# Input-normalisation stage of the first superblock: PSUM bank tag and place of the rsqrt spread, scratch ring of the quarter builder, early weight lookahead

A Trainium2 kernel in Tile, reviewed for correctness before it was run.

## The reference

~~~python
import jax, jax.numpy as jnp
from jax import lax
import numpy as np
D_MODEL = 1024
BATCH = 1
SEQ = 2048
DEPTH = 1
CHUNK = 64
EXPAND = 2
E_A = EXPAND * D_MODEL // 2
E_B = EXPAND * D_MODEL // 2
A_GROUPS = 8
A_BLOCK = 128
B_GROUPS = 8
CONV_WIDTH = 31
PLE_DIM = 256
NORM_EPS = 1e-6
LN_EPS = 1e-5
N_IN = 3 * E_A + 3 * E_B + 2 * D_MODEL
SPLIT_IDX = [E_A, 2 * E_A, 3 * E_A, 3 * E_A + E_B, 3 * E_A + 2 * E_B,
             3 * E_A + 3 * E_B, 3 * E_A + 3 * E_B + D_MODEL]
kernel_name = "hybrid_gmlp_conformer_gated_trunk"
def _rmsnorm(x, g):
    xf = x.astype(jnp.float32)
    y = xf * lax.rsqrt(jnp.mean(xf * xf, axis=-1, keepdims=True) + NORM_EPS)
    return (y * g.astype(jnp.float32)).astype(x.dtype)
def _normalize(x):
    xf = x.astype(jnp.float32)
    mu = jnp.mean(xf, axis=-1, keepdims=True)
    var = jnp.mean(jnp.square(xf - mu), axis=-1, keepdims=True)
    return (xf - mu) * lax.rsqrt(var + LN_EPS)
def _chunk_causal_mask():
    c = jnp.arange(A_BLOCK) // CHUNK
    return c[:, None] >= c[None, :]
def _spatial_gating_branch(u, v, z, ln_g, ln_b, ws, bs):
    b_, s_, _ = v.shape
    v = (_normalize(v) * ln_g.astype(jnp.float32) + ln_b.astype(jnp.float32)).astype(u.dtype)
    ws = jnp.where(_chunk_causal_mask()[None], ws, jnp.zeros_like(ws))
    vb = v.reshape(b_, s_ // A_BLOCK, A_BLOCK, A_GROUPS, E_A // A_GROUPS)
    mixed = jnp.einsum('gij,bnjgc->bnigc', ws, vb) + bs.T[:, :, None]
    mixed = mixed.reshape(b_, s_, E_A)
    return u * mixed * jax.nn.silu(z)
def _conformer_conv_branch(a, a_gate, z, conv_w, conv_b, gn_g, gn_b):
    h = a * jax.nn.sigmoid(a_gate)
    h = lax.conv_general_dilated(
        h, conv_w[:, None, :].astype(h.dtype), window_strides=(1,),
        padding=[(CONV_WIDTH - 1, 0)], dimension_numbers=('NWC', 'WIO', 'NWC'),
        feature_group_count=E_B) + conv_b
    b_, s_, _ = h.shape
    hn = _normalize(h.reshape(b_, s_, B_GROUPS, E_B // B_GROUPS)).reshape(b_, s_, E_B)
    hn = (hn * gn_g.astype(jnp.float32) + gn_b.astype(jnp.float32)).astype(a.dtype)
    return jax.nn.silu(hn) * jax.nn.silu(z)
def setup_inputs(seed: int = 0) -> dict:
    key = jax.random.key(seed)
    ks = jax.random.split(key, 20)
    f32 = jnp.float32
    nrm = lambda k, shape, scale: jax.random.normal(k, shape, f32) * scale
    return {
        "x": nrm(ks[0], (BATCH, SEQ, D_MODEL), 1.0),
        "p": nrm(ks[1], (DEPTH, BATCH, SEQ, PLE_DIM), 1.0),
        "norm_g": 1.0 + nrm(ks[2], (DEPTH, D_MODEL), 0.05),
        "w_in": nrm(ks[3], (DEPTH, D_MODEL, N_IN), D_MODEL ** -0.5),
        "b_in": nrm(ks[4], (DEPTH, N_IN), 0.02),
        "a_ln_g": 1.0 + nrm(ks[5], (DEPTH, E_A), 0.05),
        "a_ln_b": nrm(ks[6], (DEPTH, E_A), 0.02),
        "a_ws": nrm(ks[7], (DEPTH, A_GROUPS, A_BLOCK, A_BLOCK), A_BLOCK ** -0.5),
        "a_bs": 1.0 + nrm(ks[8], (DEPTH, A_GROUPS, A_BLOCK), 0.1),
        "b_conv_w": nrm(ks[9], (DEPTH, CONV_WIDTH, E_B), CONV_WIDTH ** -0.5),
        "b_conv_b": nrm(ks[10], (DEPTH, E_B), 0.02),
        "b_gn_g": 1.0 + nrm(ks[11], (DEPTH, E_B), 0.05),
        "b_gn_b": nrm(ks[12], (DEPTH, E_B), 0.02),
        "w_pa": nrm(ks[13], (DEPTH, E_A, D_MODEL), E_A ** -0.5),
        "w_pb": nrm(ks[14], (DEPTH, E_B, D_MODEL), E_B ** -0.5),
        "w_out": nrm(ks[15], (DEPTH, D_MODEL, D_MODEL), D_MODEL ** -0.5),
        "ple_norm_g": 1.0 + nrm(ks[16], (DEPTH, D_MODEL), 0.05),
        "w_ple_gate": nrm(ks[17], (DEPTH, D_MODEL, D_MODEL), D_MODEL ** -0.5),
        "w_ple": nrm(ks[18], (DEPTH, PLE_DIM, D_MODEL), PLE_DIM ** -0.5),
        "final_g": 1.0 + nrm(ks[19], (D_MODEL,), 0.05),
    }
def reference(x, p, norm_g, w_in, b_in, a_ln_g, a_ln_b, a_ws, a_bs, b_conv_w, b_conv_b,
              b_gn_g, b_gn_b, w_pa, w_pb, w_out, ple_norm_g, w_ple_gate, w_ple, final_g):
    for i in range(DEPTH):
        h = _rmsnorm(x, norm_g[i])
        proj = jnp.einsum('bsd,dn->bsn', h, w_in[i]) + b_in[i]
        u, v, za, ab, ab_gate, zb, g_a, g_b = jnp.split(proj, SPLIT_IDX, axis=-1)
        y_a = _spatial_gating_branch(jax.nn.gelu(u), jax.nn.gelu(v), za,
                                     a_ln_g[i], a_ln_b[i], a_ws[i], a_bs[i])
        y_b = _conformer_conv_branch(ab, ab_gate, zb, b_conv_w[i], b_conv_b[i],
                                     b_gn_g[i], b_gn_b[i])
        merged = (jax.nn.sigmoid(g_a) * jnp.einsum('bse,ed->bsd', y_a, w_pa[i])
                  + jax.nn.sigmoid(g_b) * jnp.einsum('bse,ed->bsd', y_b, w_pb[i]))
        x = x + jnp.einsum('bsd,de->bse', merged, w_out[i])
        ple_gate = jax.nn.sigmoid(jnp.einsum('bsd,de->bse', _rmsnorm(x, ple_norm_g[i]), w_ple_gate[i]))
        x = x + ple_gate * jnp.einsum('bsk,kd->bsd', p[i], w_ple[i])
    return _rmsnorm(x, final_g)
_drawn_inputs = setup_inputs
def setup_inputs(seed=0):
    import zlib
    import numpy as np
    out = dict(_drawn_inputs(seed))
    spreads = {}
    factors = {'b_in': 5.833,
     'a_ln_g': 6.916,
     'a_ln_b': 31.952,
     'a_bs': 3.316,
     'b_conv_b': 8.0,
     'b_gn_g': 5.645,
     'b_gn_b': 26.707,
     'ple_norm_g': 25.757}
    for name, (base, spread) in spreads.items():
        noise = np.random.default_rng([zlib.crc32(name.encode()), seed]).standard_normal(out[name].shape)
        drawn = base * np.exp(spread * noise) if base else spread * noise
        out[name] = __import__('jax').numpy.asarray(drawn.astype(out[name].dtype))
    for name, factor in factors.items():
        out[name] = (out[name] * factor).astype(out[name].dtype)
    return out
~~~

## The kernel before

This version passed the check below.

Parts that the change does not touch are left out, as marked.

~~~python
from contextlib import ExitStack
import concourse.bass as bass
import concourse.tile as tile
from concourse import mybir
from concourse._compat import with_exitstack
F32 = mybir.dt.float32
F32R = mybir.dt.float32r
AF = mybir.ActivationFunctionType
ALU = mybir.AluOpType
PSUM = bass.MemoryType.PSUM
P = 128
S = 2048
D = 1024
KT = D // P
TAPS = 31
HALO = TAPS - 1
PLE_K = 2
T = 512
NB = S // T
NT = T // P
RMS_EPS = 1e-6
LN_EPS = 1e-5
LATENCY, SAME = 130.0, {"dve": 60.0, "act": 60.0}
TABLE, DMA_NS, DMA_RATE = 1283.0, 2000.0, 360.0
WINDOW, GRACE, SWITCH = 1500, 50.0, 100
W = 2 * T
NS = S // W
WARM = 12
AHEAD, PACE = 12.0, (0.35, 0.35, 0.2, 0.65, 0.5)
LAG = (600, 600, 600, 600, 1000)
EARLY = 24
BUFS = {"B": 28, "c": 2, "d": 4, "w": 7, "r": 4, "s": 4, "a": 7, "n": 4}
ORDER = "G0 A0 z0 A1 G1 a0 b0 A2 z1 G2 a1 b1 A3 z2 G3 a2 b2 z3 a3 b3".split()
ORDER = [(o[0], int(o[1])) for o in ORDER]
PARTS = ("T1", "B11", "B22", "B21", "T2", "T3", "T4")
ALL = slice(0, T)
class Plan:
# ... lines 38 to 45 left out
    def add(self, engine, ns, ins, out, *ins_, also=(), table=None):
        me, wait, tiles = len(self.ops), set(), set()
        aps = [(a, False) for a in ins_ if hasattr(a, "offset")] + [(a, True) for a in (out, *also)]
        for a, writes in aps:
# ... lines 50 to 69 left out
    def fix_order(self):
        ops, seq = self.ops, self.schedule()
        last = {}
        for i in seq:
            engine, many = ops[i][0], ops[i][2]
            for ins in many if isinstance(many, list) else [many]:
                if engine in last:
                    info = mybir.DependencyInfo(mybir.DependencyClass.NoSync, mybir.DependencyReason.DATA)
                    self.tc.add_manual_dep(ins.ins, last[engine], info, reason="plan")
                last[engine] = ins.ins.name
    def schedule(self):
        ops, rank = self.ops, self.rank
        n = len(ops)
        by_rank = sorted(range(n), key=lambda i: rank[i])
        users = [[] for _ in range(n)]
        left = [len(op[3]) for op in ops]
        for i, op in enumerate(ops):
            for p in op[3]:
# ... lines 88 to 105 left out
        def slot(i):
            at = 0.0
            for t in ops[i][4]:
                if t in begun:
# ... lines 110 to 115 left out
                if k >= bufs:
                    if len(freed[tag]) <= k - bufs:
                        return None
                    at = max(at, sorted(freed[tag])[k - bufs])
            return at
        while len(order) < n:
            while gone[by_rank[oldest]]:
                oldest += 1
            best = None
            for e, c in cand.items():
                picks = []
                for i in c:
                    if rank[i] > rank[by_rank[oldest]] + WINDOW:
                        continue
                    at = slot(i)
                    if at is not None:
                        picks.append((max(free[e], ready[i], at), i))
                if not picks:
                    continue
                t0 = min(picks)[0]
                near = [(t, i) for t, i in picks if t <= t0 + GRACE]
                start, i = min(near, key=lambda p: rank[p[1]] + (0 if ops[p[1]][5] in (None, table) else SWITCH))
                if best is None or start < best[0]:
                    best = (start, e, i)
            start, e, i = best
            ns = ops[i][1]
            if ops[i][5] not in (None, table) or isinstance(ops[i][2], list) and len(ops[i][2]) > 1:
                table = ops[i][5]
                ns += TABLE
# ... lines 145 to 164 left out
class Sup:
    def __init__(self, s):
        self.s = s
        self.tok = slice(s * W, (s + 1) * W)
        self.at, self.raw, self.bv = {}, None, {}
        self.gu, self.sz, self.sg, self.hc = {}, {}, {}, {}
class Block:
# ... lines 172 to 178 left out
):
    nc = tc.nc
    pe = nc.tensor
    cst = ctx.enter_context(tc.tile_pool(name="cst", bufs=1))
    sb = ctx.enter_context(tc.tile_pool(name="sb", bufs=1))
    psp = ctx.enter_context(tc.tile_pool(name="psp", bufs=1, space=PSUM))
    far = ctx.enter_context(tc.tile_pool(name="far", bufs=1, space=bass.MemoryType.DRAM))
# ... lines 186 to 191 left out
    def ts(out, a, s0, s1, op0, op1=ALU.bypass):
        ins = nc.vector.tensor_scalar(out, a, s0, s1, op0, op1)
        plan.add("dve", out.free_size() / (0.96 if a.space == PSUM or out.free_size() < 256 else 1.92) + 170, ins, out, a, s0, s1)
    def ac(out, a, func, **kw):
        both = func == AF.Ln
        load = [nc.scalar.preload_act_table_set("natural_log_exp_and_others")] if both else []
        ins = nc.scalar.copy(out, a) if func == AF.Copy and not kw else nc.scalar.activation(out, a, func, **kw)
        table = None if func in (AF.Copy, AF.Identity, AF.Square) else AF.Ln if func == AF.Exp else func
        ns = out.free_size() / 1.2 + (163 if a.space == PSUM else 195) + 97 * sum(not isinstance(v, float) for v in kw.values())
# ... lines 201 to 213 left out
    def ring(tag, shape, dt=F32):
        return sb.tile([P, *shape], dt, name=tag, tag=tag, bufs=BUFS[tag])
    def work(dt=F32):
        return ring("a", [T], dt)
    class Tiles(list):
        pass
    def slots(n, dt=F32R):
        four = [[ring("B", [2, T], dt) for _ in range(n)] for _ in range(KT // 2)]
        out = []
        for i in range(n):
# ... lines 224 to 226 left out
    def psum(tag="ps", bufs=6):
        return psp.tile([P, T], F32, name=tag, tag=tag, bufs=bufs)
    def dram(name, shape):
        t = far.tile([P, *shape], F32, name=name, tag=name)
        plan.far.add(t.name if hasattr(t, "name") else t[:].name)
        return t
    zero = work(F32R)
    memset(words(zero), 0.0)
    for _ in range(WARM):
        ps = psum()
        mm(ps, zero[:, :P], zero, True, True)
    eps = cst.tile([P, 2], F32, name="eps")
    memset(eps[:, 0:1], RMS_EPS)
    memset(eps[:, 1:2], LN_EPS)
    vec = cst.tile([P, 8, KT], F32, name="vec")
    g_x, g_aln, b_aln, b_cv, g_gn, b_gn, g_pl, g_fi = (vec[:, i, :] for i in range(8))
    half = cst.tile([P, 3, KT], F32, name="half")
    con = cst.tile([P, 2, P], F32, name="con")
    ident, o1024 = con[:, 0, :], con[:, 1, :]
    conr = cst.tile([P, 2, P], F32R, name="conr")
    centre, o128 = conr[:, 0, :], conr[:, 1, :]
    bi = cst.tile([P, 64], F32, name="bi")
    ws = cst.tile([P, KT, P], F32, name="ws")
    bt = cst.tile([P, KT, P], F32, name="bt")
    cw = cst.tile([P, KT, TAPS], F32, name="cw")
    shapes = {"xs": [3, 2 * NT], "bst": [2 * NT, 2, 6], "mv": [2 * NT, 2], "vs": [3, 2 * NT]}
    small = {k: cst.tile([P, *v], F32, name=k) for k, v in shapes.items()}
# ... lines 254 to 260 left out
    def load_more_constants():
        con2 = work()[:, : 2 * P].rearrange("p (c i) -> p c i", i=P)
        dma(con2, consts[:, 2:4, :])
        ac(conr, con2, AF.Copy)
        dma(bi, b_in)
        dma(cw, conv_w)
        none = work()[:, : KT * HALO].rearrange("p (g i) -> p g i", i=HALO)
        memset(none, 0.0)
        dma(glu[:, :, :HALO], none)
    def setup_mixer():
        dma(ws, wsT)
        dma(bt, bs.partition_broadcast(P))
        memset(ws[64:128, :, 0:64], 0.0)
        for c in range(2):
            ps = psum()
            mm(ps, o1024, ws[:, 4 * c : 4 * c + 4, :], True, True)
            pv = ps.rearrange("p (g i) -> p g i", i=P)
            for j in range(4):
                g = 4 * c + j
# ... lines 280 to 282 left out
    part_a = dram("part_a", [KT, S])
    glu = dram("glu", [KT, HALO + S])
    far_of = [{k: dram(f"{k}{s}", [KT, W]) for k in ("V", "ya", "yb", "ga", "gb", "zb")} for s in range(NS)]
    for k in ("ya", "yb"):
# ... lines 287 to 291 left out
    def load_w(w, n, keep=False, stay=False, use=True):
        shape = list(w.shape[1:])[1:]
        if stay:
            hi, lo = (ring("B", [2, T], F32R).rearrange("p c (k i) -> p (c k) i", i=P) for _ in range(2))
        else:
            hi, lo = ring("w", shape, F32R), ring("w", shape, F32R)
        kept = kept_w.get((w.name, n))
        if kept and use:
            for t, d in zip((hi, lo), kept):
                dma(t, d)
            return hi, lo
        raw = ring("r", shape)
        dma(raw, w[n])
        split(hi, lo, raw)
# ... lines 306 to 310 left out
    def load_units(s, w, pairs, keep=True):
        got = [[] for _ in pairs]
        if (w.name, pairs[0], 0) in kept_w:
            for i in range(7):
                for n, g in zip(pairs, got):
                    g.append(ring("w", [2, KT // 2, P], F32R))
                    dma(g[i], kept_w[w.name, n, i])
            return got
        src = []
        for n in pairs:
            raw = [ring("r", [2, T]) for _ in range(2)]
            for i in range(2):
                dma(raw[i], w[n, i].rearrange("p (c i) -> p c i", i=T))
            a21, a11, a22, a12 = raw[0][:, 0, :], raw[0][:, 1, :], raw[1][:, 0, :], raw[1][:, 1, :]
            src.append({"a21": a21, "a11": a11, "a22": a22, "a12": a12})
        def total(out, a, b):
            for q in src:
                q[out] = ring("s", [T])
                tt(q[out], q[a], q[b], ALU.add)
        total("s1", "a21", "a22")
        total("s2", "a11", "s1")
        for i, name in enumerate(("s1", "a11", "s4", "a12", "s2", "s3", "a22")):
# ... lines 333 to 336 left out
            for n, q, g in zip(pairs, src, got):
                t = ring("w", [2, KT // 2, P], F32R)
                flat = t.rearrange("p c k i -> p c (k i)")
                split(flat[:, 0, :], flat[:, 1, :], q[name])
# ... lines 341 to 345 left out
    def product(w, xh, xl, h=ALL):
        hi, lo = w
        ps = psum()[:, h]
        most = list(range(KT - 2))
        order = [(a, k) for k in most for a in "hm"] + [("l", k) for k in most] + [(a, k) for k in (KT - 2, KT - 1) for a in "hml"]
        for j, (a, k) in enumerate(order):
            mm(ps, (lo if a == "l" else hi)[:, k, :], (xl if a == "m" else xh)[k][:, h], j == 0, j == 3 * KT - 1)
        return ps
    def part(ps, w, x, start):
        n = KT // 2
        order = [(a, k) for k in range(n) for a in "hm"] + [("l", k) for k in range(n)]
        for j, (a, k) in enumerate(order):
            wk, xk = w[:, int(a == "l"), k, :], x[int(a == "m")][k]
            mm(ps, wk, xk, start and j == 0, j == 3 * n - 1, skip_group_check=True)
    def parts_of_unit(w, X):
        s1, a11, s4, a12, s2, s3, a22 = w
        e = psum()
        part(e, s1, X["T1"], True)
        p5 = work()
        ac(p5, e, AF.Copy, scale=-1.0)
        yield
        a = psum()
        part(a, a11, X["B11"], True)
        b = psum()
        ac(b, a, AF.Copy, scale=-1.0)
        yield
# ... lines 372 to 375 left out
        part(b, s2, X["T2"], False)
        u2 = work()
        ac(u2, b, AF.Copy)
        tt(u2, e, u2, ALU.subtract)
# ... lines 380 to 385 left out
    def units(ws, X):
        todo, out = [parts_of_unit(w, X) for w in ws], {}
        while len(out) < len(ws):
            for i, u in enumerate(todo):
                try:
                    next(u)
                except StopIteration as end:
                    out[i] = end.value
        return [out[i] for i in range(len(ws))]
    def unit(w, X):
        return units([w], X)[0]
    def activated(got, func, n0):
        out = {}
        for (q, h), src in got.items():
            dst = src if src.space != PSUM else work()
            ac(dst, src, func, bias=bi[:, n0 + q : n0 + q + 1])
            out[q, h] = dst
        return out
    def rsqrt(v, e, out, h=ALL, t=None, y=None):
        if t is None:
            t, y = work()[:, h], work()[:, h]
        ac(t, v, AF.Ln, bias=eps[:, e : e + 1])
        ac(y, t, AF.Exp, scale=-0.5)
# ... lines 409 to 412 left out
        ac(tmp, v, AF.Ln, bias=eps[:, e : e + 1])
        ac(out, tmp, AF.Exp, scale=-0.5)
        tt(tmp, out, out, ALU.mult)
        stt(tmp, v, (RMS_EPS, LN_EPS)[e], tmp, ALU.add, ALU.mult)
        stt(out, tmp, 3.0, out, ALU.subtract, ALU.mult)
        ts(out, out, -0.5, None, ALU.mult)
    def add_square(acc, src, first, sq):
        if first:
            ac(acc, src, AF.Square)
            return
        ac(sq, src, AF.Square)
        tt(acc, acc, sq, ALU.add)
    def p_split(i):
        b = blocks[i]
        b.ph, b.pl = (ring("d", [PLE_K, T], F32R) for _ in range(2))
        for k in range(PLE_K):
            p = work()
            dma(p, pT[:, k, b.tok])
            split(b.ph[:, k, :], b.pl[:, k, :], p)
    def st_ple(i, c, w):
        hi, lo = w
        b = blocks[i]
        for j in range(4):
            ps = psum()
            for k in range(PLE_K):
                wh, wl = hi[:, 2 * j + k, :], lo[:, 2 * j + k, :]
                mm(ps, wh, b.ph[:, k, :], k == 0, False)
                mm(ps, wh, b.pl[:, k, :], False, False)
                mm(ps, wl, b.ph[:, k, :], False, k == PLE_K - 1)
            t = work()
            ac(t, ps, AF.Copy)
            dma(ple[:, 4 * c + j, b.tok], t)
    def x_square(b, t):
        b.xs = small["xs"]
        xt = ring("r", [D])
        dma(xt, x[b.s * W + t * P : b.s * W + (t + 1) * P, :])
        ac(xt, xt, AF.Square, accum_out=b.xs[:, 0, t : t + 1])
    def x_rms(b, h):
        c = slice(h * NT, h * NT + NT)
        v, r, tmp = (b.xs[:, i, c] for i in range(3))
        ts(v, v, 1.0 / D, None, ALU.mult)
        rsqrt_small(v, 0, r, tmp)
    def x_spread(b, h):
        if h == 1:
            b.rx = ring("r", [2, T])
        ps, dg = psum(), work()
        for t in range(NT):
            r = b.xs[:, 1, h * NT + t : h * NT + t + 1]
            ts(dg[:, t * P : (t + 1) * P], ident, r, float(D), ALU.mult, ALU.mult)
        mm(ps, o1024, dg, True, True)
        ac(b.rx[:, h, :], ps, AF.Copy)
    def put(b, name, k, src):
        hi, lo = b.at[name]
        split(hi[k], lo[k], src)
    def x_raw(b, k):
        if k == 0:
            b.raw = slots(2)
        hi, lo = b.raw
        for kt in (k, 4 + k):
            xt = work()
            dma(xt, xT[:, kt, b.tok.start + T : b.tok.stop])
            ac(hi[kt], xt, AF.Copy, scale=g_x[:, kt : kt + 1])
            stt(lo[kt], xt, g_x[:, kt : kt + 1], words(hi[kt]), ALU.mult, ALU.subtract)
    def x_quarters(b, k):
        names = ("B11", "B21", "T1", "T2", "T3", "T4", "B22")
        for n in names:
            if k % 2 == 0:
                two = [ring("B", [2, T], F32R) for _ in range(2)]
                for hl, t in zip(b.at.setdefault(n, ([], [])), two):
                    hl.extend(t[:, i, :] for i in range(2))
        x1, x2 = (ring("r", [2, T]) for _ in range(2))
        for xt, kt in ((x1, k), (x2, 4 + k)):
            dma(xt, xT[:, kt, b.tok].rearrange("p (c i) -> p c i", i=T))
            stt(xt, xt, g_x[:, kt : kt + 1], b.rx, ALU.mult, ALU.mult)
        b11, b12, b21, b22 = x1[:, 0, :], x1[:, 1, :], x2[:, 0, :], x2[:, 1, :]
        put(b, "B11", k, b11)
        put(b, "B21", k, b21)
        tt(b11, b11, b12, ALU.subtract)
        put(b, "T1", k, b11)
        tt(b11, b22, b11, ALU.add)
        put(b, "T2", k, b11)
        tt(b12, b12, b22, ALU.subtract)
        put(b, "T3", k, b12)
        tt(b21, b21, b11, ALU.subtract)
        put(b, "T4", k, b21)
        put(b, "B22", k, b22)
    def st_v(b, h, j, w):
        c, kk = divmod(j, 4)
        hi, lo = w
        if kk == 0:
            b.vps, b.bst = [psum() for _ in range(NT)], small["bst"]
            if h == 1:
                b.bv[c] = ring("s", [T])
                dma(b.bv[c], b_v[c * T : (c + 1) * T].partition_broadcast(P))
        for k in range(2):
            kt = kk + 4 * k
            two = [x[kt] for x in b.raw] if h == 1 else [x[kk] for x in b.at[f"B{k + 1}1"]]
            for t in range(NT):
                hs, ls = (a[:, t * P : (t + 1) * P] for a in two)
                mm(b.vps[t], hs, hi[:, k, :], kt == 0, False)
                mm(b.vps[t], ls, hi[:, k, :], False, False)
                mm(b.vps[t], hs, lo[:, k, :], False, kt == KT - 1)
        if kk == 3:
            for t in range(NT):
                v = work()
                if h == 1:
                    r = b.xs[:, 1, h * NT + t : h * NT + t + 1]
                    stt(v, b.vps[t], r, b.bv[c], ALU.mult, ALU.add)
                else:
                    tt(v, b.vps[t], b.bv[c], ALU.add)
                ac(v, v, AF.Gelu_apprx_tanh)
                st = b.bst[:, h * NT + t, c, :]
                plan.add("dve", 682, nc.vector.bn_stats(st, v), st, v)
                dma(far_of[b.s]["V"][:, h * NT + t, c * T : (c + 1) * T], v)
    def v_rms(b):
        b.mv = mv = small["mv"]
# ... lines 529 to 534 left out
    def v_group(b, g):
        v = ring("r", [2 * NT, P])
        dma(v, far_of[b.s]["V"][:, :, g * P : (g + 1) * P])
        for t in range(2 * NT):
# ... lines 539 to 542 left out
    def st_u(b, j, w):
        b.gu[j] = activated(unit(w, b.at), AF.Gelu_apprx_tanh, 2 * j)
    def st_za(b, j, w):
        vs = [v_group(b, 2 * j + q) for q in range(2)]
        sz = activated(unit(w, b.at), AF.Silu, 16 + 2 * j)
        gu = b.gu.pop(j)
        for (q, h), z in sz.items():
            g = 2 * j + q
            pm = psum()
            for t in range(NT):
                mm(pm[:, t * P : (t + 1) * P], vs[q][:, h * NT + t, :], ws[:, g, :], t == 0, True, skip_group_check=True)
# ... lines 554 to 559 left out
    def st_keep(b, j, w, func, n0, name):
        keep_unit(b, j, unit(w, b.at), func, n0, name)
    def keep_unit(b, j, got, func, n0, name):
        for (q, h), t in activated(got, func, n0 + 2 * j).items():
            dma(far_of[b.s][name][:, 2 * j + q, h * T : (h + 1) * T], t)
        done.add((name, b.s, j))
    def st_gate(b, j, w):
        b.sg[j] = activated(unit(w, b.at), AF.Sigmoid, 32 + 2 * j)
    def st_ab(b, j, w):
        got, sg = unit(w, b.at), b.sg.pop(j)
        for (q, h), src in got.items():
            g = 2 * j + q
            t = sg[q, h]
            stt(t, src, bi[:, 24 + g : 25 + g], t, ALU.add, ALU.mult)
            at = HALO + b.s * W + h * T
            dma(glu[:, g, at : at + T], t)
        for q in range(2):
            conv(b, 2 * j + q)
    behind = []
    done = {None}
    def more(n=10**6):
        for i in range(n):
            if not behind or behind[0][1] not in done:
                return i
            behind.pop(0)[0]()
        return n
    def conv(b, g):
        a, hcs = [], []
        def load():
            hc = ring("c", [HALO + W])
            hcs.append(hc)
            dma(hc, glu[:, g, b.s * W : b.s * W + W + HALO])
        def tap(j):
            def go():
                plan.lag = LAG[pace.now]
                if j == 0:
                    a.extend(ring("d", [W]) for _ in range(2))
                src, dst, s = hcs[0][:, j : j + W], a[j % 2], cw[:, g, j : j + 1]
                if j == 0:
# ... lines 599 to 607 left out
        def centred(h):
            c, sq = (t[:, h * T : (h + 1) * T] for t in a)
            hi, lo = ring("n", [T], F32R), ring("n", [T], F32R)
            split(hi, lo, c)
            xc = centred.xc = psum("pq", 2)
            mm(xc, centre, hi, True, False)
            mm(xc, centre, lo, False, True)
            ac(sq, xc, AF.Square)
            hi, lo = ring("n", [T], F32R), ring("n", [T], F32R)
            split(hi, lo, sq)
            var = centred.var = psum("pq", 2)
            mm(var, o128, hi, True, False)
            mm(var, o128, lo, False, True)
# ... lines 621 to 624 left out
        def finish_b(h):
# ... lines 626 to 628 left out
            ac(y, y, AF.Silu, bias=b_gn[:, g : g + 1], scale=g_gn[:, g : g + 1])
            z = ring("n", [T])
            dma(z, far_of[b.s]["zb"][:, g, h * T : (h + 1) * T])
            tt(z, y, z, ALU.mult)
            put_y(z, b, "yb", g, h)
        behind.insert(max(0, len(behind) - EARLY), (load, None))
        behind.extend([(f, None) for f in [tap(j) for j in range(TAPS)] + [mean]])
        for h in range(2):
            behind.extend([(lambda h=h: centred(h), None), (lambda h=h: finish_b(h), ("zb", b.s, g // 2))])
        if b.s and g >= KT // 2:
            behind.append((sums, None))
    def y_sums(b, name, k):
        x1, x2 = (ring("r" if name == "ya" else "d", [2, T]) for _ in range(2))
        for t, kt in ((x1, k), (x2, 4 + k)):
            dma(t, far_of[b.s][name][:, kt, :].rearrange("p (c i) -> p c i", i=T))
        b11, b12, b21, b22 = x1[:, 0, :], x1[:, 1, :], x2[:, 0, :], x2[:, 1, :]
        tt(b11, b11, b12, ALU.subtract)
        tt(b12, b12, b22, ALU.subtract)
        tt(b22, b22, b11, ALU.add)
        tt(b21, b21, b22, ALU.subtract)
        for i, t in enumerate((x1, x2)):
            dma(far_of[b.s][name + "sum"][:, k, 2 * i : 2 * i + 2, :], t)
    def split_load(hi, lo, src):
        t = ring("d", [2, T])
        dma(t, src)
        split(hi, lo, t)
    def y_part(b, name, part):
        b.y = {} if not hasattr(b, "y") else b.y
        sums = {"T1": 0, "T3": 1, "T4": 2, "T2": 3}
        for k in (0, 2):
            if part in sums:
                src = far_of[b.s][name + "sum"][:, k : k + 2, sums[part], :]
            else:
                kt, h = 4 * (part[1] == "2") + k, T * (part[2] == "2")
                src = far_of[b.s][name][:, kt : kt + 2, h : h + T]
            two = [ring("B", [2, T], F32R) for _ in range(2)]
            split_load(*two, src)
            for hl, t in zip(b.y.setdefault((name, part), ([], [])), two):
# ... lines 667 to 672 left out
    def gate_tile(b, name, n):
        t = work()
        dma(t, far_of[b.s][name][:, n, b.h])
        return t
    def y_load(b, name):
        b.y = {} if not hasattr(b, "y") else b.y
        b.y[name] = hi, lo = slots(2)
        for k in range(KT):
            t = work()
            dma(t, far_of[b.s][name][:, k, b.h])
            split(hi[k], lo[k], t)
# ... lines 684 to 698 left out
    def st_pb(b, n, w):
        if n == 0:
            b.mh, b.ml = slots(2)
        t, m = gate_tile(b, "gb", n), work()
        dma(m, part_a[:, n, b.tok])
        tt(t, product(w, *b.y["yb"]), t, ALU.mult)
        tt(t, m, t, ALU.add)
        split(b.mh[n], b.ml[n], t)
    def st_pb2(b, js, ws):
        for j, got in zip(js, units(ws, found(b, "yb"))):
            for q, h in ((0, 1), (1, 1), (0, 0), (1, 0)):
                src, n, i = got[q, h], 2 * j + q, blocks[2 * b.s + h]
                t, m = gate_tile(i, "gb", n), work()
                dma(m, part_a[:, n, i.tok])
                tt(t, src, t, ALU.mult)
# ... lines 714 to 718 left out
    def st_out(b, n, w, h=ALL, first=None):
        first = n == 0 if first is None else first
        xt = work()[:, h]
        dma(xt, xT[:, n, b.i * T + h.start : b.i * T + h.stop])
        if first and h.start == 0:
            (b.X,) = slots(1, F32)
            b.xnh, b.xnl = slots(2)
            b.ss, b.r = ring("s", [T]), None
        x1 = b.X[n][:, h]
        tt(x1, product(w, b.mh, b.ml, h), xt, ALU.add)
        add_square(b.ss[:, h], x1, first, xt)
    def rms(b, h=ALL, bank=("ps", 6)):
        if b.r is None:
            b.r = ring("s", [T])
        ps = psum(*bank)[:, h]
        mm(ps, o1024, b.ss[:, h], True, True)
        rsqrt(ps, 0, b.r[:, h], h)
    def x1_norm(b, k, h=ALL):
        t = work()[:, h]
        stt(t, b.X[k][:, h], half[:, 0, k : k + 1], b.r[:, h], ALU.mult, ALU.mult)
        split(b.xnh[k][:, h], b.xnl[k][:, h], t)
    def st_pgate(b, n, w, h=ALL, p=None):
        first = n == 0
        if p is None:
            p = work()
            dma(p, ple[:, n, b.tok])
        s = work()[:, h]
        ac(s, product(w, b.xnh, b.xnl, h), AF.Sigmoid)
        x2 = b.X[n][:, h]
        tt(s, s, p, ALU.mult)
        tt(x2, x2, s, ALU.add)
        add_square(b.ss[:, h], x2, first, s)
    def finish(b, k, h=ALL):
        o = b.X[k][:, h]
# ... lines 753 to 756 left out
    sups = [Sup(s) for s in range(NS)]
    seq = []
    def do(f, *a):
        seq.append((0.0, None, lambda w: f(*a)))
    def std(w, n, f, *a):
        b = a[0]
        late = w in (w_out, w_pg)
        keep, use = late and b.i == 0, not (late and b.s)
        seq.append((5.5, lambda: load_w(w, n, keep, use=use), lambda got: f(*a, got)))
    def two(b, n0, j, f, *more):
        seq.append((19.1, lambda: load_units(b.s, w_s, [n0 // 2 + j])[0], lambda got: f(b, j, got, *more)))
    def pair(load, run):
        seq.append((19.1, load, run))
        seq.append((19.1, None, lambda w: None))
    def mix(products, rest):
        n = len(products) - 2
        for j, p in enumerate(products):
            std(*p)
            for r in rest[max(0, j - 1) * len(rest) // n : j * len(rest) // n]:
                do(*r)
    def v_items(b, h):
        return [(w_v, j, st_v, b, h, j) for j in range(8)]
    def ple_of(i, c, w):
        if w:
            ple_w[c] = w
        st_ple(i, c, ple_w[c])
    ple_w = {}
    def front(b, first, then):
        def G(j):
            two(b, 32, j, st_gate)
            two(b, 24, j, st_ab)
        def A(j):
            two(b, 0, j, st_u)
            two(b, 16, j, st_za)
        def zb(j):
            two(b, 40, j, st_keep, AF.Silu, 40, "zb")
        def ga(j):
            two(b, 48, j, st_keep, AF.Sigmoid, 48, "ga")
        def gb(j):
            two(b, 56, j, st_keep, AF.Sigmoid, 56, "gb")
        square = [(x_square, b, t) for t in range(2 * NT)]
        rms, spread = ([(f, b, h) for h in range(2)] for f in (x_rms, x_spread))
        quarters = [(x_quarters, b, k) for k in range(4)]
        if first:
            beside = [square[4:6], square[6:], rms[1:], [], square[:2] + spread[1:], square[2:4], rms[:1] + [(p_split, 0)], [(p_split, 1)]]
            for j, v in enumerate(v_items(b, 1)):
                if j < 4:
                    do(x_raw, b, j)
                if j == 1:
                    do(load_constants)
                std(*v)
                for e in beside[j]:
                    do(*e)
            do(load_more_constants)
            for j in range(2 * NB):
                i, c = divmod(j, 2)
                seq.append((5.5, (lambda c=c: load_w(w_ple, c)) if i == 0 else None, lambda got, i=i, c=c: ple_of(i, c, got)))
                if j == 0:
                    do(*spread[0])
                if c:
                    do(*quarters[i])
                    if i + 2 < NB:
                        do(p_split, i + 2)
            for j in range(8):
                seq.append((5.5, lambda j=j: load_w(w_v, j, True), lambda got, j=j: st_v(b, 0, j, got)))
            do(setup_mixer)
        else:
            for j, v in enumerate(v_items(b, 1)):
                std(*v)
                if j == 0:
                    do(*spread[0])
                if j >= 4:
                    do(*quarters[j - 4])
            mix(v_items(b, 0), [])
        do(v_rms, b)
        if not first:
            do(pace, 3)
        for f, j in ORDER:
            if (f, j) == ORDER[-1]:
                do(*then)
            dict(G=G, A=A, z=zb, a=ga, b=gb)[f](j)
            if not first and (f, j) in (("z", 1), ("z", 2)):
                do(y_sums, b, "ya", 2 * j - 2)
                do(y_sums, b, "ya", 2 * j - 1)
    def part_a_of(s, rest):
        both = blocks[2 * s : 2 * s + 2]
        for j in range(KT):
            us = 11.0
            seq.append((us, lambda j=j: load_w(w_pa, j), lambda got, j=j: [st_pa(i, j, got) for i in both]))
            for r in rest[j * len(rest) // KT : (j + 1) * len(rest) // KT]:
                do(*r)
    def part_a_of2(b, rest0, rest1):
        for js, rest in (([0, 1], rest0), ([2, 3], rest1)):
            for r in rest:
                do(*r)
            if js[0] == 0:
                pair(lambda js=js: load_units(b.s, w_pa2, js, False), lambda ws, js=js: st_pa2(b, js, ws))
            else:
                pair(lambda js=js: load_units(b.s, w_pa2, js, False), lambda ws, js=js: st_pa2(b, js, ws))
    def back(s, then):
        b, i1, i0 = sups[s], *blocks[2 * s : 2 * s + 2]
        if s == 0:
            i0, i1 = i1, i0
# ... lines 860 to 865 left out
        else:
            pair(lambda: load_units(s, w_pb2, [0, 1], False), lambda ws: st_pb2(b, [0, 1], ws))
            for j in (2, 3):
                if j == 3:
                    do(m_load, i0)
                    do(m_load, i1)
                seq.append((19.1, lambda j=j: load_units(s, w_pb2, [j], False), lambda ws, j=j: st_pb2(b, [j], ws)))
        for n in range(KT):
            std(w_out, n, st_out, i0, n)
# ... lines 875 to 877 left out
        if then:
            mix([(w_pg, n, st_pgate, i1, n) for n in range(KT)], then[:3] + rest + then[3:4])
            return [(rms, i1, ALL, ("pq", 2))] + [(finish, i1, k) for k in range(KT)] + then[4:]
        held = {}
        def last(n, h):
            def run(w):
                held[n] = w or held[n]
                if n % 2 == 0 and w:
                    held["p"] = ring("d", [2, T])
                    dma(held["p"], ple[:, n : n + 2, i1.tok])
                p = held.setdefault((n, "p"), held["p"][:, n % 2, :])
                st_pgate(i1, n, held[n], h, p[:, h])
            return run
        halves = [slice(0, T // 2), slice(T // 2, T)]
        for n in range(KT):
            seq.append((2.9, lambda n=n: load_w(w_pg, n, stay=n < 6, use=False), last(n, halves[0])))
            if n == 2:
                do(rms, i0)
        rest = [(finish, i0, k) for k in range(KT)]
        rest[4:4] = [(rms, i1, halves[0])]
        for n in range(KT):
            seq.append((2.9, None, last(n, halves[1])))
            for r in rest[n * len(rest) // KT : (n + 1) * len(rest) // KT]:
                do(*r)
        do(rms, i1, halves[1])
        for h in halves:
            for k in range(KT):
                do(finish, i1, k, h)
    def y_both(s, name):
        for i in blocks[2 * s : 2 * s + 2]:
            y_load(i, name)
    def pace(i):
        pace.now = i
    pace(0)
    do(load_vectors)
    front(sups[0], True, (y_both, 0, "ya"))
    b = sups[1]
    early = [(x_square, b, t) for t in (4, 5, 6, 7)] + [(x_rms, b, 1)] + [(x_raw, b, k) for k in range(4)]
    do(pace, 1)
    part_a_of(0, early + [(x_square, b, t) for t in range(4)] + [(x_rms, b, 0), (x_spread, b, 1)])
    do(pace, 2)
    front(sups[1], False, (y_load, blocks[0], "yb"))
    do(pace, 4)
    rest = back(0, [(y_part, sups[1], "ya", p) for p in PARTS])
    part_a_of2(sups[1], rest, [(lambda: more(),), (y_parts, sups[1], "yb")])
    back(1, [])
    got, ahead, at = {}, 0, 0.0
    due = 0.0
    for j, (us, load, run) in enumerate(seq):
        while ahead < len(seq) and (ahead <= j or at < (AHEAD if j > 12 else 6.0)):
            n, ld, _ = seq[ahead]
            if callable(ld):
                got[ahead] = ld()
            elif ld == "same":
                got[ahead] = next(got[k] for k in range(ahead - 1, -1, -1) if k in got)
            at += n
            ahead += 1
        run(got.get(j))
        at -= us
        due += us * PACE[pace.now]
        due -= more(int(due))
        if not behind:
            due = 0.0
    plan.fix_order()
def kernel(**inputs):
    import numpy as np
    import concourse.bacc as bacc
    from concourse.bass_utils import run_bass_kernel_spmd
    def arr(name):
        return np.asarray(inputs[name])
    def wtiles(w):
        k, n = w.shape
        return w.reshape(k // P, P, n // P, P).transpose(2, 1, 0, 3)
    def cols(v):
        return v.reshape(-1, P).T
    x = arr("x")[0]
    p = arr("p")[0, 0]
    w_in = arr("w_in")[0]
    names = ["norm_g", "a_ln_g", "a_ln_b", "b_conv_b", "b_gn_g", "b_gn_b", "ple_norm_g"]
    eye = np.eye(P, dtype=np.float32)
    one = np.ones((P, P), np.float32)
    def pairs(w):
        n = w.shape[1] // P // 2
        w = w.reshape(2, 4, P, n, 2, P).transpose(3, 0, 2, 4, 1, 5)[:, :, :, ::-1]
        return w.reshape(n, 2, P, D)
    arrays = {
        "x": x,
        "xT": x.reshape(S, KT, P).transpose(2, 1, 0),
        "pT": p.reshape(S, PLE_K, P).transpose(2, 1, 0),
        "w_s": pairs(w_in),
        "w_v": w_in[:, D : 2 * D].reshape(2, 4, P, 2, 512).transpose(3, 1, 2, 0, 4).reshape(8, P, 2, 512),
        "w_pa": wtiles(arr("w_pa")[0]),
        "w_pa2": pairs(arr("w_pa")[0]),
        "w_pb": wtiles(arr("w_pb")[0]),
        "w_pb2": pairs(arr("w_pb")[0]),
# ... lines 973 to 985 left out
    args = [
        nc.dram_tensor(k, v.shape, mybir.dt.from_np(v.dtype), kind="ExternalInput").ap() for k, v in arrays.items()
    ]
    args.append(nc.dram_tensor("outT", (P, KT, S), F32, kind="ExternalOutput").ap())
# ... lines 990 to 994 left out
~~~

## The change

The change aims to relieve pressure on the shared rings during start-up of the first superblock. `x_spread` takes its PSUM tile from the two "pq" banks, which are idle there, instead of the six "ps" banks. Odd steps of `x_quarters` use the idle "c" ring as scratch instead of the busy "r" ring. The first half's spread is placed later in the PLE loop, and the early weight lookahead is trimmed so that fewer loads compete at the start.

~~~diff
--- before.py
+++ after.py
@@ -454,9 +454,9 @@
         rsqrt_small(v, 0, r, tmp)
     def x_spread(b, h):
         if h == 1:
             b.rx = ring("r", [2, T])
-        ps, dg = psum(), work()
+        ps, dg = psum("pq", 2), work()
         for t in range(NT):
             r = b.xs[:, 1, h * NT + t : h * NT + t + 1]
             ts(dg[:, t * P : (t + 1) * P], ident, r, float(D), ALU.mult, ALU.mult)
         mm(ps, o1024, dg, True, True)
@@ -479,9 +479,12 @@
             if k % 2 == 0:
                 two = [ring("B", [2, T], F32R) for _ in range(2)]
                 for hl, t in zip(b.at.setdefault(n, ([], [])), two):
                     hl.extend(t[:, i, :] for i in range(2))
-        x1, x2 = (ring("r", [2, T]) for _ in range(2))
+        if b.s == 0 and k % 2:
+            x1, x2 = (ring("c", [HALO + W])[:, :W].rearrange("p (c i) -> p c i", i=T) for _ in range(2))
+        else:
+            x1, x2 = (ring("r", [2, T]) for _ in range(2))
         for xt, kt in ((x1, k), (x2, 4 + k)):
             dma(xt, xT[:, kt, b.tok].rearrange("p (c i) -> p c i", i=T))
             stt(xt, xt, g_x[:, kt : kt + 1], b.rx, ALU.mult, ALU.mult)
         b11, b12, b21, b22 = x1[:, 0, :], x1[:, 1, :], x2[:, 0, :], x2[:, 1, :]
@@ -810,9 +813,9 @@
             do(load_more_constants)
             for j in range(2 * NB):
                 i, c = divmod(j, 2)
                 seq.append((5.5, (lambda c=c: load_w(w_ple, c)) if i == 0 else None, lambda got, i=i, c=c: ple_of(i, c, got)))
-                if j == 0:
+                if j == 2:
                     do(*spread[0])
                 if c:
                     do(*quarters[i])
                     if i + 2 < NB:
@@ -923,9 +926,9 @@
     back(1, [])
     got, ahead, at = {}, 0, 0.0
     due = 0.0
     for j, (us, load, run) in enumerate(seq):
-        while ahead < len(seq) and (ahead <= j or at < (AHEAD if j > 12 else 6.0)):
+        while ahead < len(seq) and (ahead <= j or at < (AHEAD if j > 12 else 5.0)):
             n, ld, _ = seq[ahead]
             if callable(ld):
                 got[ahead] = ld()
             elif ld == "same":
~~~

## The check

The check is the build for the chip, then a run in the instruction-level simulator with its race detector on. The run must end, and the outputs must be finite and agree with the reference within bounds. The ways it can end:

A. it passes
B. a data race: two accesses to the same memory (SBUF, PSUM or DRAM) that nothing orders, a PSUM bank conflict among them
C. a semaphore race: a wait that different increments can meet, or an increment or clear that is not ordered with a wait and can change what the wait sees
D. deadlock or hang: instructions wait on each other for ever, whether the build finds the cycle, the simulator stops, or the run times out
E. NaN or inf turns up in an output or on the way
F. wrong values: finite, but they differ from the reference by more than the check allows
G. a read of memory that was never written or still holds another tile's data, or an access out of bounds
H. the build refuses the kernel: no space, an operand or instruction that the hardware rules do not allow, or a check of the builder such as low-precision accumulation
I. the chip stops the program with an error

## The review, before the run

**Order of `b.rx` (most risk).** `b.rx` is one "r" tile of `[2, T]`. `x_spread(b, 1)` allocates it and writes `b.rx[:, 1, :]`. `x_spread(b, 0)` writes `b.rx[:, 0, :]`. Every `x_quarters(b, k)` reads both halves: `stt(xt, xt, g_x[:, kt : kt + 1], b.rx, ALU.mult, ALU.mult)`.

On the first superblock, `spread[1:]` sits in `beside[4]`, so half 1 is written during the `v_items` loop. Half 0 comes from `do(*spread[0])` in the loop over `2 * NB = 8` trips, with `i, c = divmod(j, 2)`:

- j=0: `ple_of(0, 0)`. The old code ran `spread[0]` here.
- j=1: `ple_of(0, 1)`, then `if c: do(*quarters[i])` issues `x_quarters(b, 0)`.
- j=2: `ple_of(1, 0)`, then the new `if j == 2` issues `x_spread(b, 0)`.
- j=3: `ple_of(1, 1)`, then `x_quarters(b, 1)`.

The main loop calls `run(got.get(j))` strictly in `seq` order, and lookahead moves only loads. So `x_quarters(b, 0)` is traced before the only write of `b.rx[:, 0, :]`. Tile then sees a read followed by a write and keeps the write behind the read. `fix_order` works on the same dependencies and cannot restore the intended order. Quarters 1 to 3 are in order; quarter 0 is not.

**What those bytes hold.** Tag "r" has 4 slots. Before `b.rx` is allocated, the ring has served the raw tiles of the first `w_v` loads (`[2, 512]`) and `x_square` tiles (`[D]`) for t=4..7 and t=0,1. Each fills 1024 floats, as large as `[2, T]`. At least nine tiles have passed through four slots, so the first 2 KiB per partition of `b.rx` still belong to an earlier tile. They are not virgin NaN memory. The simulator refuses such a read. Without that refusal, the values would be finite weights or squares, and B11, B21, T1 to T4 for k-tiles 0 and 4 would be wrong.

**Race.** Quarter 0 is ordered after the half-1 write and before the late half-0 write. The earlier "r" tile's release precedes the first write of `b.rx`. Nothing here is unordered.

**"c" ring in odd quarters.** The tile is `[HALO + W]` = 1054 floats. `[:, :W]` gives 1024, and the rearrange with `i=T` gives `[2, T]`, matching the DMA source and `b.rx`. The two slots hold x1 and x2 of quarter 1, then of quarter 3. The convs that use "c" start with `st_ab`, traced later. Safe.

**"pq" banks.** Six "ps" and two "pq" fill the eight banks. `x_spread` fills one bank, `[P, 512]` F32, with one matmul having start and stop set. In superblock 0 nothing else uses "pq" yet.

In superblock 1, `x_spread` may fall between `centred` and `finish_b`, which hold `xc` and `var`. It then waits for a `finish_b`, whose `zb` input was stored during the first front and which does not need `b.rx`. `rms(..., ("pq", 2))` already shares these banks with the convs. A slot cycle looks unlikely.

**Lookahead 5.0.** One 5.5 weight is loaded ahead instead of two. `ahead <= j` still guarantees that each load precedes its use. Safe.

**Second superblock.** There `spread[0]` runs at v item j == 0 and the quarters start at j >= 4, after `x_spread(b, 1)` in `part_a_of`. Both halves are written before use, and `b.s == 0` keeps the "r" scratch there. Safe.

**Numerics.** No formula, dtype or accumulation order changes. Apart from the `rx` order, the values would match the old version.

**Least trust:** `if j == 2: do(*spread[0])` against `if c: do(*quarters[i])` at j == 1.

A 3%, B 2%, C 1%, D 3%, E 5%, F 4%, G 80%, H 2%, I 0%.

Forecast: G

## The result

The version read memory that it had not written, or went out of bounds.

~~~text
RuntimeError: Attempt to read data for sbuf tensor r_396 (id: 72) accessed memory that's potentially conflicting with
  - r_390 (line 215, id: 70)
~~~

## The repair

A later version passed the same check. Against the failing version:

~~~diff
--- before.py
+++ after.py
@@ -795,32 +795,32 @@
             two(b, 40, j, st_keep, AF.Silu, 40, "zb")
         def ga(j):
             two(b, 48, j, st_keep, AF.Sigmoid, 48, "ga")
         def gb(j):
             two(b, 56, j, st_keep, AF.Sigmoid, 56, "gb")
         square = [(x_square, b, t) for t in range(2 * NT)]
         rms, spread = ([(f, b, h) for h in range(2)] for f in (x_rms, x_spread))
         quarters = [(x_quarters, b, k) for k in range(4)]
         if first:
-            beside = [square[4:6], square[6:], rms[1:], [], square[:2] + spread[1:], square[2:4], rms[:1] + [(p_split, 0)], [(p_split, 1)]]
+            beside = [[], square[4:6], square[6:] + rms[1:], [], square[:2] + spread[1:], square[2:4], rms[:1] + [(p_split, 0)], [(p_split, 1)]]
             for j, v in enumerate(v_items(b, 1)):
                 if j < 4:
                     do(x_raw, b, j)
                 if j == 1:
                     do(load_constants)
                 std(*v)
                 for e in beside[j]:
                     do(*e)
             do(load_more_constants)
             for j in range(2 * NB):
                 i, c = divmod(j, 2)
                 seq.append((5.5, (lambda c=c: load_w(w_ple, c)) if i == 0 else None, lambda got, i=i, c=c: ple_of(i, c, got)))
-                if j == 2:
+                if j == 1:
                     do(*spread[0])
                 if c:
                     do(*quarters[i])
                     if i + 2 < NB:
                         do(p_split, i + 2)
             for j in range(8):
                 seq.append((5.5, lambda j=j: load_w(w_v, j, True), lambda got, j=j: st_v(b, 0, j, got)))
             do(setup_mixer)
         else:
~~~

## Which parts matter

Each of these was run through the same check:

- only the part of the repair at lines 804 to 804 (from `beside = [square[4:6], square[6:], rms[1:], [], square[:2] + spread[1:`) of the failing version: read memory that it had not written, or went out of bounds, as before
- only the part of the repair at lines 817 to 817 (from `if j == 2:`) of the failing version: passed the check

## Why

**The fault.** `b.rx` is one tile of the "r" ring, shape `[2, T]`. It is filled by two calls: `x_spread(b, 1)` allocates it and writes half 1, and `x_spread(b, 0)` writes half 0, each through `ac(b.rx[:, h, :], ps, AF.Copy)`. Each `x_quarters(b, k)` reads both halves at once in `stt(xt, xt, g_x[:, kt : kt + 1], b.rx, ALU.mult, ALU.mult)`.

In the first superblock half 1 is written from `beside[4]`. Half 0 is written in the loop `for j in range(2 * NB)`, where `i, c = divmod(j, 2)`. The change moved it from `if j == 0:` to `if j == 2:`. In code order the failing version does this:

- j = 0: `ple_of(0, 0)`, and no spread any more.
- j = 1: `ple_of(0, 1)`; c is 1, so `do(*quarters[i])` appends `x_quarters(b, 0)`.
- j = 2: `ple_of(1, 0)`, then `x_spread(b, 0)`.
- j = 3: `x_quarters(b, 1)`.

The driver calls `run(got.get(j))` in `seq` order, and lookahead moves only the load callbacks. So the first read of half 0 is traced before its only write. Tile can only keep that later write behind the read; it cannot supply the missing value.

**The message.** The ring has `"r": 4` slots. By the time `beside[4]` reaches `x_spread(b, 1)`, at least five raw `w_v` tiles of `[2, 512]` and six `x_square` tiles of `[D]` have been taken from it, each 1024 floats. The slot of `b.rx` therefore held earlier data. Writing half 1 replaces 512 of the 1024 floats; the other 512 still belong to the earlier tile. Reading the whole of `b.rx` touches them, and the simulator reports `r_396` conflicting with `r_390`. Counting on from the left-out lines 201 to 213, line 215 is the `return sb.tile(...)` of `ring`, which fits an "r" tile.

**The repair.** Changing `if j == 2:` to `if j == 1:` is the cure. In trip 1 the `do(*spread[0])` stands before `if c:`, so half 0 is written before `x_quarters(b, 0)`. The real value is now there when it is read, so the fault is gone and not just hidden. This line alone passed the check.

The new `beside` list moves the four `x_square` calls for t = 4 to 7 one step later; `x_rms(b, 1)` stays in `beside[2]`, now behind the last two of them. It does not touch the order of spread 0 against quarter 0. Alone it failed as before, so it is not the cure.

The rest of the change stays in the repaired version: the "pq" bank in `x_spread`, the "c" scratch in odd quarters, and the lookahead of 5.0. With all three in place the check passed, so none of them causes the failure.

**Not settled.** The message does not name the reading instruction. That `r_396` is `b.rx` is inferred from the code and from the one-line repair that passes. Whether `r_390` was a weight tile or a square tile is not shown. The message of the partial run that failed is not printed, only its class.

## On a chip

Yes, by the code: the read is ordered before the only write of half 0, so the chip would multiply the first 512 tokens of k-tiles 0 and 4 by whatever an earlier "r" tile left there. The result would be wrong activations, and nothing shown suggests the chip would report an error. No run on a chip is shown.

## The review in hindsight

The review was right. The deciding step was unrolling `for j in range(2 * NB)` with `divmod(j, 2)`, which placed `x_quarters(b, 0)` at j = 1 and the moved spread at j = 2. It then showed that the unwritten half lay in a reused "r" slot, so the read would be refused as another tile's bytes; this settled G over E or F.

One detail is off. It says that without the refusal "B11, B21, T1 to T4 for k-tiles 0 and 4 would be wrong". T3 comes from `tt(b12, b12, b22, ALU.subtract)`, and both operands are the c = 1 halves, scaled by `b.rx[:, 1, :]`, which was already written. B11, B21, T1, T2 and T4 would be wrong; T3 and B22 would not. The forecast does not depend on this.

Its findings that the "pq" banks, the "c" scratch and the shorter lookahead are safe agree with the repaired version, which keeps all three and passes.

## What to carry to other kernels

When a change moves a producer inside an unrolled loop, write out the trips and find the first consumer, including one guarded by a different condition such as `if c:` beside `if j == 2:`. A tile filled in parts by separate calls needs this check for each part, because one part written early gives the tile its slot while the rest may still hold an earlier tile's data. Dependency tracking keeps dependent accesses in the order in which the code is traced; it does not repair a read traced before its write.
